# A change to a kernel

A Trainium2 kernel in raw Bass. Each change is traced through the code before it is run; then its result is given, and at the end why.

## The inputs

From the reference program:

~~~python
D_MODEL = 1024
BATCH = 1
SEQ = 128
DEPTH = 2
DEC_BATCH = 1
DEC_SEQ = 256
PAST_LEN = 128
GRID_W = 64
N_EVEN = (DEPTH + 1) // 2
N_ODD = DEPTH // 2
H_RET = 4
RET_DK = 128
RET_DV = 128
RET_W = H_RET * RET_DV
RET_CHUNK = 128
H_DIFF = 4
DIFF_QK = 64
DIFF_V = 128
DIFF_W = H_DIFF * DIFF_V
Q_BLOCK = 128
ROPE_BASE = 10000.0
HY_BANDS = 16
HY_EMB = 1 + 2 * HY_BANDS
HY_FH = 64
HY_DECAY_TARGET = 1e-2
HY_FAST = 0.3
HY_SLOW = 1.5
HY_SHIFT = 0.05
N_EXPERTS = 16
N_GROUPS = 4
TOP_K = 2
D_FF_EXPERT = 512
ALPHA = (2 * DEPTH) ** 0.25
BETA = (8 * DEPTH) ** -0.25
LN_EPS = 1e-5
kernel_name = 'hybrid_retention_diffattn_hyena_moe_diffusion_step'
~~~

The reference program's inputs, by name, type and shape:

~~~text
x_prompt: float32 [1, 128, 1024]
x_sample: float32 [1, 256, 1024]
cache_diff_k: float32 [1, 1, 128, 4, 128]
cache_diff_v: float32 [1, 1, 128, 4, 128]
state_ret_fwd: float32 [1, 1, 4, 128, 128]
state_ret_bwd: float32 [1, 1, 4, 128, 128]
c: float32 [1, 1024]
c_ctx: float32 [1024]
ada_w: float32 [2, 1024, 6144]
ada_b: float32 [2, 6144]
ln_w: float32 [2, 2, 1024]
ln_b: float32 [2, 2, 1024]
ev_w_in: float32 [1, 1024, 3584]
ev_w_out: float32 [1, 1024, 1024]
ret_decay_fwd: float32 [1, 4]
ret_decay_bwd: float32 [1, 4]
ret_gn_w: float32 [1, 512]
diff_lambda: float32 [1, 4, 64]
diff_subln_w: float32 [1, 128]
hy_w_in: float32 [1, 1024, 3072]
hy_conv_w: float32 [1, 3, 3072]
hy_conv_b: float32 [1, 3072]
hy_ffn_w1: float32 [1, 33, 64]
hy_ffn_b1: float32 [1, 64]
hy_ffn_w2: float32 [1, 64, 64]
hy_ffn_b2: float32 [1, 64]
hy_ffn_w3: float32 [1, 64, 2048]
hy_freq: float32 [1, 64]
hy_filter_bias: float32 [1, 1024]
hy_w_out: float32 [1, 1024, 1024]
router_w: float32 [1024, 16]
router_bias: float32 [16]
moe_w_gate: float32 [2, 16, 1024, 512]
moe_w_up: float32 [2, 16, 1024, 512]
moe_w_down: float32 [2, 16, 512, 1024]
~~~

## The kernel

This version passes the check below. Parts that the changes do not touch are left out, as marked.

~~~python
import math
from contextlib import ExitStack
import concourse.bass as bass
from concourse import mybir
import numpy as np
F32 = mybir.dt.float32
I32 = mybir.dt.int32
ACT = mybir.ActivationFunctionType
ALU = mybir.AluOpType
AX = mybir.AxisListType.X
P = 128
D = 1024
KT = D // P
NT = 3
T = NT * P
# ... lines 16 to 21 left out
BLK = 128
MAX_BLOCKS = NE + 2 * T // BLK
HY_T = 24
FH = 64
# ... lines 26 to 50 left out
def constants():
# ... lines 52 to 58 left out
    n_ctx, n_smp = 2 * CTX - 1, 2 * (T - CTX) - 1
# ... lines 60 to 93 left out
    for L in (CTX, T - CTX):
# ... lines 95 to 97 left out
        feats.append(np.concatenate([t, np.cos(ang), -np.sin(ang)], axis=-1).T)
        deltas = np.abs(np.linspace(math.log(1e-2) / 1.5, math.log(1e-2) / 0.3, D, dtype=np.float32)).astype(np.float64)
        wins.append(np.exp(-t * deltas[None, :]) + 0.05)
    feats = np.concatenate(feats, axis=1)
    win = np.concatenate(wins, axis=0)
    return {k: np.ascontiguousarray(v, dtype=np.float32) for k, v in
            dict(c_keep=keep, c_mix=mix, c_dft=dft, c_feat=feats, c_win=win).items()}
def trunk_program(nc, a, out):
    ctx = ExitStack()
    with ctx:
        def sb(name, shape, dt=F32):
            return ctx.enter_context(nc.sbuf_tensor(name, shape, dt))
        def sem(name):
            return ctx.enter_context(nc.semaphore(name))
        ring = sb("ring", [P, RING, CHUNK])
        x = sb("x", [P, NT, D])
        hT = sb("hT", [P, KT, T])
# ... lines 115 to 119 left out
        bank = [ctx.enter_context(nc.psum_tensor(f"bank{i}", [P, 512], F32))[:, :] for i in range(8)]
        slots = nc.dram_tensor("slot_rows", [(MAX_BLOCKS + 2) * BLK, D], F32).ap()
        gates = nc.dram_tensor("gate_rows", [2, 2, 2, D], F32).ap()
        def at(off, *dims, rows=P, src=arena):
            n = math.prod(dims)
            v = src[0:rows, off:off + n]
            if len(dims) == 2:
                return v.rearrange("p (a b) -> p a b", b=dims[1])
            if len(dims) == 3:
                return v.rearrange("p (a b c) -> p a b c", b=dims[1], c=dims[2])
            return v
        top = [0]
        def tiny(*dims, rows=P):
            off = top[0]
            top[0] += math.prod(dims)
            return at(off, *dims, rows=rows, src=small)
# ... lines 136 to 139 left out
        hf = hT[:, :, :].rearrange("p k t -> p (k t)")
# ... lines 141 to 158 left out
        hy_cols = tiny(104)
        ffn_cols = tiny(3, rows=FH)
        ada_bias = at(0, 6 * D, rows=2)
        mod_rows = [at(6144, 6 * D, rows=2), ada_bias]
        cond_rows = at(18432, P, rows=16)
        hy_rows = at(18560, P, rows=104)
        proj = at(0, NT, EV_CHUNKS, 512)
        QR, KR, VR, GR, QD, KD, VD = range(EV_CHUNKS)
        mixc = at(12288, M_N)
        qdT = at(10752, H, T)
        kdT = at(12288, H, T)
# ... lines 170 to 177 left out
        zeros = at(18432, D, rows=BLK)
        decay_bwd = s1[:, 0]
        qrT = at(0, H, T, src=hf)
        krT = at(1536, H, T, src=hf)
        rope_tmp = at(0, 512, src=xf)
        qxi = at(0, 4, H, P, src=xf)
        kz23 = at(2048, 2, 512, src=xf)
        ck_raw = at(2560, 512, src=xf)
        probs = at(0, 2, 2, 384, src=xf)
        adiff = at(1536, 2, 384, src=xf)
        adT = at(2304, 2, 384, src=xf)
        h_tok = at(0, NT, D)
        slot_in = at(3072, D, rows=BLK)
        slot_inT = at(4096, KT, BLK)
        silu_g = at(5120, FT * BLK)
        act_T = at(5632, FT, BLK)
        yT = at(6144, KT, BLK)
        slot_out = at(7168, D, rows=BLK)
        picked = at(8192, NT, 2, D)
# ... lines 197 to 207 stand in the diff
        arg = at(16384, T, rows=FH)
        turns = at(16768, T, rows=FH)
        sinT = at(19072, T, rows=FH)
        w1 = at(9216, FH, rows=EMB)
        w2 = at(9344, FH, rows=FH)
        LN_AT = [(0, 4096), (14336, None), (6144, 10240), (14336, None)]
        R0 = 9000
        def rt(k, *dims):
            return at(R0 + 48 * k, *dims)
        score, sel, selm, eq, oh0, oh1, mask, soff = [rt(k, NT, NE) for k in range(8)]
        hi2, lo2 = rt(8, NT * NG, 2), rt(9, NT * NG, 2)
        m1, m2, gs, pen = [at(R0 + 480 + 12 * k, NT * NG) for k in range(4)]
# ... lines 220 to 235 left out
        ring_full = [sem(f"ring_full{s}") for s in range(RING)]
        const_in, x_in, mix_in, hy_in_s, adab_in = [sem(n) for n in ("const_in", "x_in", "mix_in", "hy_in", "adab_in")]
        mixc_in, ck_in = sem("mixc_in"), sem("ck_in")
        act_chain, dve_chain = sem("act_chain"), sem("dve_chain")
        cond_act, condT_mm, condT_rdy = sem("cond_act"), sem("condT_mm"), sem("condT_ready")
        ada_mm, mod_row, modT_mm, modT_rdy = sem("ada_mm"), sem("mod_row"), sem("modT_mm"), sem("modT_ready")
        gate_out = sem("gate_out")
        xT_mm, hT_act, hT_dve = sem("xT_mm"), sem("hT_act"), sem("hT_dve")
        lg_rdy, tab_act, tab_dve = sem("lg_ready"), sem("tab_act"), sem("tab_dve")
        proj_mm, proj_act, proj_dve = sem("proj_mm"), sem("proj_act"), sem("proj_dve")
        qkT_mm, qkT_act, qkT_dve = sem("qkT_mm"), sem("qkT_act"), sem("qkT_dve")
        rsc_mm, rsc_dve, kz_dve, kv_mm, kv_act, kv_dve = [sem(n) for n in (
            "rsc_mm", "rsc_dve", "kz_dve", "kv_mm", "kv_act", "kv_dve")]
        ret_mm, ret_var, ret_sd, ret_dve = [sem(n) for n in ("ret_mm", "ret_var", "ret_sd", "ret_dve")]
        dsc_mm, dmax, dexp, dcomb, daT_mm, daT, dpv_mm = [sem(n) for n in (
            "dsc_mm", "dmax", "dexp", "dcomb", "daT_mm", "daT", "dpv_mm")]
        att_ss, att_sd, att_dve = sem("att_ss"), sem("att_sd"), sem("att_dve")
        cT_mm, cT_act, cT_dve = sem("cT_mm"), sem("cT_act"), sem("cT_dve")
        mix_mm = [sem("mix_mm0"), sem("mix_mm1")]
# ... lines 255 to 262 stand in the diff
            "row_in", "rowT_mm", "rowT", "gate_mm", "silu", "up_mm", "act", "down_mm", "downT", "back_mm",
            "slot_evac", "slot_stored")} for layer in range(2)]
        fmm, farg, fsin = sem("filter_mm"), sem("filter_arg"), sem("filter_sin")
        hyc_mm, hyc = sem("hycols_mm"), sem("hycols")
        hy_mm, hy_act, hy_dve = sem("hy_mm"), sem("hy_act"), sem("hy_dve")
        w3_in, win_in, dft_in = sem("w3_in"), sem("win_in"), sem("dft_in")
        tap_mm, tap_dve, sp_mm, sp_act, ut_mm, ut_act, us_mm, us_dve, inv_mm, inv_dve = [sem(n) for n in (
            "tap_mm", "tap_dve", "spec_mm", "spec_act", "ut_mm", "ut_act", "us_mm", "us_dve", "inv_mm", "inv_dve")]
        lnrow_in = sem("lnrow_in")
        gathered = [sem(f"gathered{t}") for t in range(NT)]
        out_done = sem("out_done")
        idle_set = sem("idle_set")
        router_in = sem("router_in")
        first_in = sem("first_in")
        x_out = sem("x_out")
        OUT_DMAS = 4
        def cols(w, c):
            return w[:, c * 512:(c + 1) * 512].rearrange("(k p) n -> p k n", p=P)
        def chunk_src(n):
            if n < EVIN:
                return cols(a["ada_w"][0], n)
# ... lines 284 to 292 left out
        def used(n):
# ... lines 294 to 301 left out
            if n < HYOUT:
                return hy_mm, 4 * (n - HYIN + 1)
# ... lines 304 to 310 left out
        def expert_weights(sp, layer, e, s):
            for j, name in enumerate(("moe_w_gate", "moe_w_up", "moe_w_down")):
                src = a[name][layer].rearrange("e d f -> (e d) f")
                rows = D if j < 2 else 512
                src = src[bass.ds(e * rows, rows), :].rearrange("(k p) n -> p k n", p=P)
                dst = slot8(s + j) if j < 2 else slot4(s + j)
                sp.dma_start(dst, src).then_inc(ring_full[(s + j) % RING], 16)
        block = ctx.enter_context(nc.Block())
        def counter(eng, name, value):
            reg = eng.alloc_register(name)
            eng.reg_mov(reg, value)
            return reg
        def wait_counted(eng, semaphore, reg, step):
            eng.wait_ge(semaphore, reg)
            eng.reg_add(reg, reg, step)
        def ln_rows(pool, n):
            off = LN_AT[n][0]
            l, s = n // 2, n % 2
            g = at(off, 2, D)
            pool.wait_ge(gate_out, 16 * 4 * (l + 1))
            for group in range(2):
                pool.dma_start(g[:, group, :], gates[l, s, group:group + 1, :].to_broadcast([P, D])).then_inc(lnrow_in, 16)
            pool.dma_start(at(off + 2 * D, D), a["ln_w"][l, s:s + 1, :].to_broadcast([P, D])).then_inc(lnrow_in, 16)
            pool.dma_start(at(off + 3 * D, D), a["ln_b"][l, s:s + 1, :].to_broadcast([P, D])).then_inc(lnrow_in, 16)
        def ln_sum(n, t):
            r = LN_AT[n][1]
            return picked[:, t, 0, :] if r is None else at(r + t * D, D)
        def pool_ln(pool, n):
            b = at(LN_AT[n][0] + 3 * D, D)
            pool.wait_ge(ln_w, NT * n + 1)
            pool.tensor_tensor(x[:, 0, :], ln_sum(n, 0), b, ALU.add).then_inc(x_rdy, 1)
        def pool_gates(pool, l):
            pool.wait_ge(mod_row, 12 * (l + 1))
            for s in range(2):
                for group in range(2):
                    c = 2 * D + 3 * D * s
                    pool.dma_start(gates[l, s, group:group + 1, :], mod_rows[l][group:group + 1, c:c + D]).then_inc(gate_out, 16)
# ... lines 348 to 355 stand in the diff
                for t in range(NT):
                    pool.indirect_dma_start(slots[:, :], bass.IndirectOffsetOnAxis(ap=idx[:, r * NT + t:r * NT + t + 1], axis=0),
                                            h_tok[:, t, :], None).then_inc(scattered, 16)
            pool.wait_ge(scattered, 16 * 6 * (l + 1))
            pool.wait_ge(table_rdy, l + 1)
            blocks = pool.value_load(table[0:1, NE:NE + 1], min_val=NE, max_val=MAX_BLOCKS)
            pool.dma_start(slot_in, slots[BLK:2 * BLK, :]).then_inc(S["row_in"], 16)
            with pool.Fori(1, blocks + 1) as b:
                pool.wait_ge(S["rowT_mm"], b)
                pool.dma_start(slot_in, slots[bass.ds(b * BLK + BLK, BLK), :]).then_inc(S["row_in"], 16)
            pool.wait_ge(S["row_in"], blocks * 16 + 16)
            pool.wait_ge(S["slot_stored"], blocks * 16 + 32)
            pool.wait_ge(S["rowT"], blocks + 1)
            pool.tensor_tensor(idle, wsel[:, 0, 0:1], wsel[:, 0, 0:1], ALU.add).then_inc(idle_set, 1)
            pool.wait_ge(idle_set, l + 1)
            for t in range(NT):
                for r in range(2):
# ... lines 373 to 390 stand in the diff
        def pe_ada(pe, l):
            if l == 0:
                pe.wait_ge(cond_act, 1)
                pe.transpose(bank[7][:, 0:16], cond_rows, ident[0:16, 0:16]).then_inc(condT_mm, 1)
                pe.wait_ge(condT_rdy, 1)
            cT = condT.rearrange("p (g k) -> p k g", g=2)
            for c in range(12):
                n = (ADA0, ADA1)[l] + c
                pe.wait_ge(*full(n))
                if c >= 2:
                    pe.wait_ge(mod_row, 12 * l + c - 1)
# ... lines 402 to 411 left out
        def pe_mod_columns(pe, l, c):
            if c in (4, 5, 10, 11):
                return
            pe.wait_ge(mod_row, 12 * l + c + 1)
# ... lines 416 to 443 left out
        def pe_mixer(pe):
# ... lines 445 to 487 left out
            def scores(u):
                t, h = divmod(u, H)
                if u >= 2:
                    pe.wait_ge(dexp, u - 1)
                for r in range(2):
# ... lines 493 to 496 left out
                    else:
                        pe.matmul(b[:, 0:2 * P], q, kdT[64 * r:64 * r + 64, h, P:T], start=True, stop=True)
# ... lines 499 to 508 left out
            def values(u):
                t, h = divmod(u, H)
# ... lines 511 to 525 left out
            for k in range(KT):
                for t in range(NT):
                    src = proj[:, t, QR if k < 4 else QD, (k % 4) * P:(k % 4 + 1) * P]
                    last = pe.transpose(bank[k][:, t * P:(t + 1) * P], src, ident)
# ... lines 530 to 533 left out
        def pe_output(pe, n0, src, done):
            for half in range(2):
                pe.wait_ge(*full(n0 + half))
                for t in range(NT):
                    for k in range(KT):
                        last = pe.matmul(bank[2 * t + half], src[:, k, t * P:(t + 1) * P], slot8(n0 + half)[:, k, :],
                                         start=k == 0, stop=k == KT - 1)
                    last.then_inc(done, 1)
        def pe_moe(pe, l, first):
# ... lines 543 to 549 left out
                    last = pe.matmul(bank[7][:, t * NE:(t + 1) * NE], hT[:, k, t * P:(t + 1) * P], router_w[:, k, :],
                                     start=k == 0, stop=k == KT - 1)
            last.then_inc(rlog_mm, 1)
            for u in range(6):
                t, half = divmod(u, 2)
                for j in range(4):
                    last = pe.transpose(bank[u][:, j * P:(j + 1) * P], hT[:, 4 * half + j, t * P:(t + 1) * P], ident)
                last.then_inc(htok_mm, 1)
            pe.wait_ge(mask_rdy, l + 1)
            for t in range(NT):
                for s in range(t + 1):
                    pe.matmul(bank[6][:, t * NE:(t + 1) * NE], tri if s == t else ones, mask[:, s, :], start=s == 0, stop=s == t)
# ... lines 562 to 569 stand in the diff
                for k in range(KT):
                    last = pe.transpose(bank[0 if k < 4 else 7][:, k % 4 * BLK:(k % 4 + 1) * BLK], slot_in[:, k * P:(k + 1) * P],
                                        ident[0:BLK, 0:BLK])
                last.then_inc(S["rowT_mm"], 1)
            def block_of_expert(b, s):
                pe.wait_ge(S["rowT"], b + 1)
                for w, bk, done in ((slot8(s), bank[1], "gate_mm"), (slot8(s + 1), bank[2], "up_mm")):
                    for f in range(FT):
                        for k in range(KT):
                            last = pe.matmul(bk[:, f * BLK:(f + 1) * BLK], w[:, k, f * P:(f + 1) * P], slot_inT[:, k, :],
                                             start=k == 0, stop=k == KT - 1)
                    last.then_inc(S[done], 1)
# ... lines 582 to 612 left out
        def pe_hyena(pe):
            pe.wait_ge(dft_in, 16 * 4)
            pe.matmul(bank[7][0:FH, 0:T], w1, feat, start=True, stop=True).then_inc(fmm, 1)
            pe.wait_ge(hT_act, 4 * 3)
            pe.wait_ge(hT_dve, 4 * 3)
            for c in range(HY_T):
                n = HYIN + c // 4
                pe.wait_ge(*full(n))
                if c >= 3:
                    pe.wait_ge(hy_dve, c - 2)
                if c == 3:
                    pe.wait_ge(fsin, 1)
                    pe.matmul(bank[7][0:FH, 0:T], w2, sinT, start=True, stop=True).then_inc(fmm, 1)
                for k in range(KT):
                    last = pe.matmul(bank[c % 3][:, 0:T], slot8(n)[:, k, (c % 4) * P:(c % 4 + 1) * P], hT[:, k, :],
                                     start=k == 0, stop=k == KT - 1)
# ... lines 629 to 672 stand in the diff
                    for i in range(4):
                        comp, m = divmod(i, 2)
                        o = 256 + (comp * 2 + m) * 256
                        last = pe.matmul(b[:, P:T], spec[:, comp, 1 + m, js], dft[:, o:o + 256], start=i == 0, stop=i == 3)
# ... lines 677 to 682 stand in the diff
                last_dft[0] = pe.matmul(o, dft[:, comp * P:(comp + 1) * P], src[:, 0, :], start=True, stop=True)
                return
            for t in range(2):
                off = 256 + (comp * 2 + t) * 256 + (m - 1) * P
                last_dft[0] = pe.matmul(o, dft[:, off:off + P], src[:, 1 + t, :], start=t == 0, stop=t == 1)
        KZ = [(proj[:, 1, KD, :], 0), (proj[:, 2, KD, :], 0), (kz23[:, 0, :], 1), (kz23[:, 1, :], 2)]
        MIX_DMAS = 3
        ZERO_STEP = 6
        ZERO_DMAS = (MAX_BLOCKS + 2) // ZERO_STEP
        CONST_ALL = 16 * 6
        def chain(eng, s, count):
            def link(ins):
                count[0] += 1
                ins.then_inc(s, 1)
                eng.wait_ge(s, count[0])
            return link
        def filter_sine(act, i):
            act.wait_ge(farg, i + 1)
            act.activation(sinT, arg, ACT.Sin).then_inc(fsin, 1)
        def hy_dst(c):
            return x0T[:, c, :] if c < 8 else ufT[:, c - 8, :] if c < 16 else vT[:, c % 2, :]
# ... lines 704 to 706 left out
        def act_modulate(act, m):
            scale, shift = mod_cols(m)
            act.wait_ge(modT_rdy, m // 2 + 1)
            for k in range(0, KT, 2):
                act.wait_ge(xT_mm, KT * m + k + 1)
                for g, ts in enumerate((slice(0, P), slice(P, T))):
                    last = act.activation(hT[:, k, ts], bank[3 + k % 4][:, ts], ACT.Identity, bias=shift(k, g), scale=scale(k, g))
                last.then_inc(hT_act, 1)
        def dve_modulate(dve, m):
            scale, shift = mod_cols(m)
            for k in range(1, KT, 2):
                dve.wait_ge(xT_mm, KT * m + k + 1)
                for g, ts in enumerate((slice(0, P), slice(P, T))):
                    last = dve.tensor_scalar(hT[:, k, ts], bank[3 + k % 4][:, ts], scale(k, g), shift(k, g), ALU.mult, ALU.add)
                last.then_inc(hT_dve, 1)
        def act_ln(act, n):
            if n == 1:
                act_ada(act, 0)
                act_ada(act, 1)
            if n % 2:
                for t in range(NT):
                    act.wait_ge(gathered[t], 32 * (n // 2 + 1))
                    act.activation(ln_sum(n, t), ln_sum(n, t), ACT.Copy, scale=wsel[:, 0, t:t + 1]).then_inc(ln_first, 1)
            if n == 1:
                act_ada(act, 2)
            for t in range(NT):
                if n == 1 and t == 2:
                    act_ada(act, 3)
                act.wait_ge(ln_var, NT * n + t + 1)
                act.activation(sd[:, t:t + 1], mv[:, t, 1:2], ACT.Sqrt, bias=eps_col, scale=1.0).then_inc(ln_sd, 1)
            for t in range(NT):
# ... lines 738 to 745 stand in the diff
            def total(t):
                r = ln_sum(n, t)
                gt = g[:, 0 if t == 0 else 1, :]
                if n % 2 == 0:
                    done = mix_mm[n // 2]
                    dve.wait_ge(done, NT + t + 1)
                    for half in range(2):
                        hs = slice(half * 512, half * 512 + 512)
                        last = dve.tensor_tensor(r[:, hs], bank[2 * t + half], gt[:, hs], ALU.mult)
                    last.then_inc(ln_in, 1)
                else:
                    dve.wait_ge(gathered[t], 32 * (n // 2 + 1))
# ... lines 758 to 778 left out
                dve.wait_ge(x_again, 32)
            total(0)
            total(1)
            inverse(0)
            total(2)
            inverse(1)
            weigh(0)
            inverse(2)
            weigh(1)
            weigh(2)
        def act_moe(act, l):
# ... lines 790 to 798 stand in the diff
            def store_before(b):
                act.wait_ge(S["slot_stored"], b * 16 + 16)
                act.wait_ge(S["back_mm"], b + 1)
                for half in range(2):
                    act.activation(slot_out[:, half * 512:half * 512 + 512], bank[5 + half][0:BLK, :], ACT.Copy).then_inc(S["slot_evac"], 1)
                act.wait_ge(S["slot_evac"], b * 2 + 2)
                act.dma_start(slots[bass.ds(b * BLK, BLK), :], slot_out).then_inc(S["slot_stored"], 16)
            with act.Fori(0, blocks) as b:
                act.wait_ge(S["gate_mm"], b + 1)
                act.activation(silu_g, bank[1][:, 0:FT * BLK], ACT.Silu).then_inc(S["silu"], 1)
                store_before(b)
                for half in range(2):
                    act.wait_ge(S["down_mm"], b * 2 + half + 1)
                    act.activation(yT[:, 4 * half:4 * half + 4, :].rearrange("p k s -> p (k s)"), bank[3 + half][:, 0:4 * BLK],
                                   ACT.Copy).then_inc(S["downT"], 1)
            if l == 0:
                act.wait_ge(S["rowT"], blocks + 1)
                act.dma_start(ada_bias, a["ada_b"][1:2, :].to_broadcast([2, 6 * D])).then_inc(adab_in, 16)
            store_before(blocks)
        def dve_moe(dve, link, l):
            S = MS[l]
            dve.wait_ge(rscore, l + 1)
# ... lines 821 to 830 left out
            def first_max(o, src, key, n):
                link(dve.tensor_reduce(rmx, src, AX, ALU.max))
                mb = rmx.rearrange("p (t o) -> p t o", o=1).to_broadcast([P, NT, n])
                link(dve.tensor_tensor(o, src, mb, ALU.is_equal))
# ... lines 835 to 841 left out
            link(dve.tensor_tensor(selm.rearrange("p t (g q) -> p (t g) q", q=4), s4,
                                   pen.rearrange("p (g o) -> p g o", o=1).to_broadcast([P, NT * NG, 4]), ALU.add))
            key = keep[:, K_KEYE:K_KEYE + NE]
            first_max(oh0, selm, key, NE)
            link(dve.scalar_tensor_tensor(selm, oh0, -BIG, selm, ALU.mult, ALU.add))
            first_max(oh1, selm, key, NE)
            dve.tensor_tensor(mask, oh0, oh1, ALU.add).then_inc(mask_rdy, 1)
            for r, oh in enumerate((oh0, oh1)):
                link(dve.tensor_tensor(eq, oh, score, ALU.mult))
                link(dve.tensor_reduce(wsel[:, r, :], eq, AX, ALU.add))
            link(dve.tensor_tensor(wsel[:, 2, :], wsel[:, 0, :], wsel[:, 1, :], ALU.add))
# ... lines 853 to 861 stand in the diff
            for m in range(2, T // BLK):
                link(dve.scalar_tensor_tensor(nblk[:, 0, :], tot, float(m * BLK), nblk[:, 0, :], ALU.is_gt, ALU.add))
            cur, nxt = 0, 1
            for step in (1, 2, 4, 8):
                dve.tensor_copy(nblk[:, nxt, 0:step], nblk[:, cur, 0:step])
                link(dve.tensor_tensor(nblk[:, nxt, step:NE], nblk[:, cur, step:NE], nblk[:, cur, 0:NE - step], ALU.add))
                cur, nxt = nxt, cur
            dve.memset(base[:, 0:1], 0.0)
            link(dve.tensor_copy(base[:, 1:NE + 1], nblk[:, cur, :]))
            dve.tensor_copy(table[0:1, :], base[0:1, :]).then_inc(table_rdy, 1)
            b3 = base[:, 0:NE].rearrange("p (o e) -> p o e", o=1).to_broadcast([P, NT, NE])
# ... lines 873 to 883 left out
            dve.wait_ge(S["rowT_mm"], 1)
            dve.tensor_copy(flat[:, 0:half], bank[0][:, 0:half])
            dve.tensor_copy(flat[:, half:], bank[7][:, 0:half]).then_inc(S["rowT"], 1)
            with dve.Fori(0, blocks) as b:
                dve.wait_ge(S["up_mm"], b + 1)
                dve.wait_ge(S["silu"], b + 1)
                dve.tensor_tensor(act_T.rearrange("p f s -> p (f s)"), silu_g, bank[2][:, 0:FT * BLK], ALU.mult).then_inc(S["act"], 1)
                dve.wait_ge(S["rowT_mm"], b + 2)
                dve.tensor_copy(flat[:, 0:half], bank[0][:, 0:half])
                dve.tensor_copy(flat[:, half:], bank[7][:, 0:half]).then_inc(S["rowT"], 1)
        def dve_ada(dve, link, l):
# ... lines 895 to 901 stand in the diff
                dve.wait_ge(ada_mm, 12 * l + c + 1)
                cs = slice(c * 512, c * 512 + 512)
                dve.tensor_tensor(mod_rows[l][:, cs], bank[c % 2][0:2, :], ada_bias[:, cs], ALU.add).then_inc(mod_row, 1)
            dve.wait_ge(modT_mm, 8 * (l + 1))
            cols2 = bank[2][:, 0:96].rearrange("p (c g) -> p c g", g=2)
            for s in range(2):
                dve.tensor_copy(modT[:, 24 * s:24 * s + 8, :], cols2[:, 24 * s:24 * s + 8, :])
# ... lines 909 to 916 stand in the diff
                             (cond_rows[8:16, :], a["c"][0].rearrange("(k p) -> k p", p=P)), (keep[:, :], a["c_keep"])):
                sp.dma_start(dst, src).then_inc(first_in, 16)
            sp.dma_start(ada_bias, a["ada_b"][0:1, :].to_broadcast([2, 6 * D])).then_inc(first_in, 16)
            def load(n):
                if n >= RING:
                    before = n - RING
                    if MOE0 <= before < ADA1:
                        expert_through(0, (before - MOE0) // 3)
                    else:
                        sp.wait_ge(*used(before))
                sp.dma_start(slot8(n), chunk_src(n)).then_inc(ring_full[n % RING], 16)
# ... lines 928 to 952 left out
        def gpsimd_program(pool):
# ... lines 954 to 963 left out
            rows = slots.rearrange("(b r) n -> r b n", r=BLK)
            for b in range(0, MAX_BLOCKS + 2, ZERO_STEP):
                pool.dma_start(rows[:, b:b + ZERO_STEP, :],
                               zeros.rearrange("p (o n) -> p o n", o=1).to_broadcast([BLK, ZERO_STEP, D])).then_inc(zeroed, 16)
# ... lines 968 to 980 left out
            pool.wait_ge(cT_mm, KT)
            pool.wait_ge(out_done, 16 * 4)
            ln_rows(pool, 0)
            pool_ln(pool, 0)
            ln_rows(pool, 1)
            pool_moe(pool, 0)
            pool_ln(pool, 1)
            pool.wait_ge(x_rdy, 2 * NT)
            pool.dma_start(dft, a["c_dft"]).then_inc(dft_in, 16)
            pool.dma_start(feat, a["c_feat"]).then_inc(dft_in, 16)
            pool_gates(pool, 1)
# ... lines 992 to 1000 stand in the diff
            pool.wait_ge(x_rdy, 9)
            ln_rows(pool, 3)
            pool_moe(pool, 1)
            pool_ln(pool, 3)
        @block.tensor
        def tensor_program(pe):
            pe.wait_ge(first_in, 16 * 4)
            pe_ada(pe, 0)
            pe.wait_ge(hy_in_s, 16 * 5)
            pe.transpose(bank[7][:, 128:232], hy_rows, ident[0:104, 0:104]).then_inc(hyc_mm, 1)
            pe.wait_ge(x_in, 32)
# ... lines 1012 to 1024 left out
        def scalar_program(act):
# ... lines 1026 to 1037 left out
            for dst, src in one_dma:
                act.dma_start(dst, src).then_inc(const_in, 16)
# ... lines 1040 to 1061 left out
            for c in range(EV_CHUNKS):
                for t in range(1 if c in ROPED else NT):
                    act.wait_ge(proj_mm, NT * c + t + 1)
                    act.activation(proj[:, t, c, :], bank[3 * (c % 2) + t], ACT.Silu if c == GR else ACT.Copy).then_inc(proj_act, 1)
            for u in range(0, 17, 2):
                act.wait_ge(qkT_mm, u + 1)
                if u < 16:
                    act.activation(QKT[u // 4][1][:, u % 4, :], bank[u % 8][:, 0:T], ACT.Copy).then_inc(qkT_act, 1)
                else:
                    act.activation(ckT.rearrange("p h t -> p (h t)"), bank[0], ACT.Copy).then_inc(qkT_act, 1)
            for s in range(2):
                act.wait_ge(kv_mm, s + 1)
                act.wait_ge(zeroed, 16 * ZERO_DMAS)
                act.activation(s_out[:, s].rearrange("p h e -> p (h e)"), bank[3 + s], ACT.Copy).then_inc(kv_act, 1)
# ... lines 1076 to 1090 left out
            for u in range(12):
# ... lines 1092 to 1097 left out
                act.activation(adT[:, u % 2, 0:n], bank[4][:, 0:n], ACT.Copy).then_inc(daT, 1)
# ... lines 1099 to 1101 left out
            for k in range(0, KT, 2):
                act.wait_ge(cT_mm, k + 1)
                act.activation(hT[:, k, :], bank[k][:, 0:T], ACT.Copy).then_inc(cT_act, 1)
# ... lines 1105 to 1110 left out
            for c in range(HY_T):
                if c == 3:
                    filter_sine(act, 1)
                act.wait_ge(hy_mm, c + 1)
                if c == 0:
                    act.wait_ge(hyc, 1)
                if c >= 18:
                    act.wait_ge(hy_dve, c - 1)
                act.activation(hy_dst(c), bank[c % 3][:, 0:T], ACT.Identity, bias=hy_cols[:, 72 + c:73 + c],
                               scale=hy_cols[:, 24 + c:25 + c]).then_inc(hy_act, 1)
            for half in range(2):
                for t in range(NT):
                    act.wait_ge(ut_mm, NT * half + t + 1)
                    act.activation(u_tok[:, t, :], bank[4 + t], ACT.Copy).then_inc(ut_act, 1)
                for m in range(NT):
                    for comp in range(2):
                        act.wait_ge(sp_mm, 2 * (NT * half + m) + comp + 1)
                        act.activation(spec[:, comp, m, :], bank[2 + comp], ACT.Copy, scale=keep[:, K_WF + m:K_WF + m + 1]).then_inc(sp_act, 1)
# ... lines 1129 to 1133 left out
        def vector_program(dve):
# ... lines 1135 to 1140 left out
            dve.tensor_copy(hy_cols, bank[7][:, 128:232]).then_inc(hyc, 1)
# ... lines 1142 to 1156 left out
            lm = at(0, 2, 64, src=xf)
# ... lines 1158 to 1160 left out
            dve.tensor_tensor(lg, lgt[:, 3, :], is0, ALU.subtract).then_inc(lg_rdy, 1)
            dve.wait_ge(tab_act, 3)
            link(dve.scalar_tensor_tensor(lam[:, 0:1], lam[:, 3:4], -LAM_INIT, lam[:, 2:3], ALU.add, ALU.subtract))
# ... lines 1164 to 1169 left out
            for c in ROPED:
                heads, cc, ss, w = (H, M_RC, M_RS, 128) if c in (QR, KR) else (2 * H, M_DC, M_DS, 64)
                q = w // 4
                for t in (1, 2):
                    dve.wait_ge(proj_mm, NT * c + t + 1)
                    src, dst = bank[3 * (c % 2) + t], proj[:, t, c, :]
                    cos = mixc[:, cc + (t - 1) * w:cc + t * w].rearrange("p (o n) -> p o n", o=1).to_broadcast([P, heads, w])
                    dve.tensor_tensor(rope_tmp.rearrange("p (h n) -> p h n", n=w), src.rearrange("p (h n) -> p h n", n=w), cos, ALU.mult)
                    s5 = src.rearrange("p (h a two q) -> p h a two q", a=2, two=2, q=q)
# ... lines 1179 to 1186 left out
            for u in range(1, 16, 2):
                dve.wait_ge(qkT_mm, u + 1)
                dve.tensor_copy(QKT[u // 4][1][:, u % 4, :], bank[u % 8][:, 0:T]).then_inc(qkT_dve, 1)
# ... lines 1190 to 1208 left out
            for t in range(NT):
# ... lines 1210 to 1219 left out
                for h in range(H):
                    last = dve.tensor_scalar(proj[:, t, QR, h * P:(h + 1) * P], b[:, h * P:(h + 1) * P], hmv[:, t, h, 0:1],
                                             hrs[:, t, h:h + 1], ALU.subtract, ALU.mult)
# ... lines 1223 to 1258 left out
            for t in range(NT):
                dve.wait_ge(att_sd, t + 1)
                link(dve.reciprocal(hrs[:, t, :], hsd_[:, t, :]))
                for h in range(H):
                    hs = slice(h * P, (h + 1) * P)
                    last = dve.scalar_tensor_tensor(proj[:, t, QD, hs], bank[5 + t][:, hs], hrs[:, t, h:h + 1], subln, ALU.mult, ALU.mult)
                last.then_inc(att_dve, 1)
            for k in range(1, KT, 2):
                dve.wait_ge(cT_mm, k + 1)
                dve.tensor_copy(hT[:, k, :], bank[k][:, 0:T]).then_inc(cT_dve, 1)
# ... lines 1269 to 1275 left out
            def filter_argument(i):
# ... lines 1277 to 1279 left out
                link(dve.tensor_scalar(arg, bank[7][0:FH, 0:T], ffn_cols[:, 1 + i:2 + i], ffn_cols[:, 0:1], ALU.add, ALU.mult))
                link(dve.tensor_scalar(turns, arg, 1 / (2 * math.pi), ROUND, ALU.mult, ALU.add))
                link(dve.tensor_scalar(turns, turns, ROUND, None, ALU.subtract))
# ... lines 1283 to 1285 left out
            filter_argument(0)
            for c in range(HY_T):
                if c == 3:
                    filter_argument(1)
                dve.wait_ge(hy_act, c + 1)
                d, s = hy_dst(c), bank[c % 3]
                w0, w2_ = hy_cols[:, c:c + 1], hy_cols[:, 48 + c:49 + c]
                dve.scalar_tensor_tensor(d[:, 1:CTX], s[:, 0:CTX - 1], w0, d[:, 1:CTX], ALU.mult, ALU.add)
                link(dve.scalar_tensor_tensor(d[:, CTX + 1:T], s[:, CTX:T - 1], w0, d[:, CTX + 1:T], ALU.mult, ALU.add))
                dve.scalar_tensor_tensor(d[:, 0:CTX - 1], s[:, 1:CTX], w2_, d[:, 0:CTX - 1], ALU.mult, ALU.add)
                last = dve.scalar_tensor_tensor(d[:, CTX:T - 1], s[:, CTX + 1:T], w2_, d[:, CTX:T - 1], ALU.mult, ALU.add)
                if c >= 16:
# ... lines 1298 to 1335 stand in the diff
            dve_modulate(dve, 3)
            dve_moe(dve, link, 1)
            dve_ln(dve, link, 3)
_INS = ['x_prompt', 'x_sample', 'cache_diff_k', 'cache_diff_v', 'state_ret_fwd', 'state_ret_bwd', 'c', 'c_ctx',
        'ada_w', 'ada_b', 'ln_w', 'ln_b', 'ev_w_in', 'ev_w_out', 'ret_decay_fwd', 'ret_decay_bwd', 'ret_gn_w',
        'diff_lambda', 'diff_subln_w', 'hy_w_in', 'hy_conv_w', 'hy_conv_b', 'hy_ffn_w1', 'hy_ffn_b1', 'hy_ffn_w2',
        'hy_ffn_b2', 'hy_ffn_w3', 'hy_freq', 'hy_filter_bias', 'hy_w_out', 'router_w', 'router_bias',
        'moe_w_gate', 'moe_w_up', 'moe_w_down']
_OUTS = [(1, 128, 1024), (1, 256, 1024), (1, 1, 128, 4, 128), (1, 1, 128, 4, 128), (1, 1, 4, 128, 128), (1, 1, 4, 128, 128)]
def kernel(**inputs):
    import concourse.bacc as _bacc
# ... lines 1347 to 1349 left out
    for name, value in [(n, inputs[n]) for n in _INS] + list(constants().items()):
        v = np.ascontiguousarray(value)
# ... lines 1352 to 1357 left out
~~~

## The check

Each version is built for the chip and then run in the instruction-level simulator with its race detector on. The run must end, and the outputs must be finite and agree with the reference within bounds. A version can fail by a data race, a semaphore race, a deadlock, NaN or inf, wrong values, a read of memory that it has not written, or a refusal by the build. The simulator fills memory that was never written with NaN and refuses most reads of bytes that still belong to an earlier tile.

## Change 1, to the kernel above

~~~diff
--- before.py
+++ after.py
@@ -197,11 +197,11 @@
         x0T = at(0, KT, T)
         ufT = at(3072, KT, T)
         u_tok = at(6144, NT, 512)
-        win = at(7680, NT, 512)
+        win = [at(7680, NT, 512), at(0, NT, 512, src=hf)]
         hsd = at(9216, 2, NT, 512)
         spec = at(12288, 2, NT, 512)
         prod = at(15360, 4, 512)
-        w3 = at(15360, 2, 512, rows=FH)
+        w3 = [at(12288, 2, 512, rows=FH), at(1536, 2, 512, rows=FH, src=hf)]
         vT = at(15360, 2, T)
         dft = at(17408, DFT_N)
         feat = at(18688, T, rows=EMB)
@@ -255,8 +255,7 @@
         ln_in, ln_var, ln_sd, ln_rstd, ln_nrm, ln_w, x_rdy = [sem(n) for n in (
             "ln_in", "ln_var", "ln_sd", "ln_rstd", "ln_nrm", "ln_w", "x_ready")]
         x_again = sem("x_again")
-        rlog_mm, rscore, htok_mm, htok_act, htok_dve = [sem(n) for n in (
-            "rlog_mm", "rscore", "htok_mm", "htok_act", "htok_dve")]
+        rlog_mm, rscore, htok_mm, htok_act = [sem(n) for n in ("rlog_mm", "rscore", "htok_mm", "htok_act")]
         mask_rdy, pos_mm, table_rdy, idx_rdy, zero_rdy, zeroed, scattered, ln_first = [sem(n) for n in (
             "mask_ready", "pos_mm", "table_ready", "idx_ready", "zero_ready", "zeroed", "scattered", "rows_scaled")]
         MS = [{n: sem(f"{n}_{layer}") for n in (
@@ -348,8 +347,7 @@
         def pool_moe(pool, l):
             S = MS[l]
             pool.wait_ge(idx_rdy, 2 * (l + 1))
-            pool.wait_ge(htok_act, 3 * (l + 1))
-            pool.wait_ge(htok_dve, 3 * (l + 1))
+            pool.wait_ge(htok_act, 6 * (l + 1))
             if l == 0:
                 pool.wait_ge(zeroed, 16 * ZERO_DMAS)
             for r in range(2):
@@ -373,18 +371,17 @@
                     pool.indirect_dma_start(picked[:, t, r, :], None, slots[:, :],
                                             bass.IndirectOffsetOnAxis(ap=idx[:, r * NT + t:r * NT + t + 1], axis=0)).then_inc(gathered[t], 16)
         def hy_half_loads(pool, half):
-            if half:
-                pool.wait_ge(us_dve, 3)
             for k in range(2):
-                pool.dma_start(w3[:, k, :], a["hy_ffn_w3"][0][:, k * D + half * 512:k * D + half * 512 + 512]).then_inc(w3_in, 16)
-            pool.dma_start(win, a["c_win"][:, half * 512:half * 512 + 512].rearrange("(t p) n -> p t n", p=P)).then_inc(win_in, 16)
+                pool.dma_start(w3[half][:, k, :], a["hy_ffn_w3"][0][:, k * D + half * 512:k * D + half * 512 + 512]).then_inc(w3_in, 16)
+            pool.dma_start(win[half], a["c_win"][:, half * 512:half * 512 + 512].rearrange("(t p) n -> p t n", p=P)).then_inc(win_in, 16)
         ROPED = (QR, KR, QD, KD)
         def act_proj_count(c):
             return sum(1 if k in ROPED else NT for k in range(c + 1))
         def dve_proj_count(c):
             return sum(2 if k in ROPED else 0 for k in range(c + 1))
+        SCALAR_CHUNKS = 8
         def bias_by_matmul(l, c):
-            return l == 1 and c < 6
+            return l == 1 and c < SCALAR_CHUNKS
         def act_ada(act, c):
             act.wait_ge(ada_mm, 12 + c + 1)
             act.activation(mod_rows[1][:, c * 512:(c + 1) * 512], bank[c % 2][0:2, :], ACT.Copy).then_inc(mod_row, 1)
@@ -562,8 +559,7 @@
             for s in range(NT):
                 last = pe.matmul(bank[6][:, NT * NE:(NT + 1) * NE], ones, mask[:, s, :], start=s == 0, stop=s == NT - 1)
             last.then_inc(pos_mm, 1)
-            pe.wait_ge(htok_act, 3 * (l + 1))
-            pe.wait_ge(htok_dve, 3 * (l + 1))
+            pe.wait_ge(htok_act, 6 * (l + 1))
             pe.wait_ge(table_rdy, l + 1)
             def rows_to_channels():
                 wait_counted(pe, S["row_in"], rows_due, 16)
@@ -629,44 +625,57 @@
                 last.then_inc(hy_mm, 1)
             pe.wait_ge(hy_dve, HY_T)
             pe.wait_ge(fsin, 2)
-            for half in range(2):
-                pe.wait_ge(w3_in, 32 * (half + 1))
+            def taps(u):
+                pe.wait_ge(w3_in, 32 * (u // NT + 1))
+                for semaphore, value in tap_banks_read[u]:
+                    pe.wait_ge(semaphore, value)
+                for r in range(2):
+                    last = pe.matmul(bank[tap_bank(u) + r], sinT[:, u % NT * P:(u % NT + 1) * P], w3[u // NT][:, r, :],
+                                     start=True, stop=True)
+                last.then_inc(tap_mm, 1)
+            tap_banks_read = [[], [], [(tap_dve, 1)], [(us_dve, 2)], [(us_dve, 3), (inv_dve, 4)], [(tap_dve, 4)]]
+            def input_to_tokens(half):
+                if half:
+                    pe.wait_ge(ut_act, NT)
                 for t in range(NT):
-                    u = NT * half + t
-                    if u >= 1:
-                        pe.wait_ge(tap_dve, u)
-                    for r in range(2):
-                        last = pe.matmul(bank[r], sinT[:, t * P:(t + 1) * P], w3[:, r, :], start=True, stop=True)
-                    last.then_inc(tap_mm, 1)
-                for t in range(NT):
-                    if half:
-                        pe.wait_ge(inv_dve, 4)
                     for j in range(4):
                         last = pe.transpose(bank[4 + t][:, j * P:(j + 1) * P], ufT[:, 4 * half + j, t * P:(t + 1) * P], ident)
                     last.then_inc(ut_mm, 1)
+            taps(0)
+            taps(1)
+            input_to_tokens(0)
+            taps(2)
+            for half in range(2):
+                if half:
+                    taps(NT + 1)
+                    taps(NT + 2)
                 pe.wait_ge(tap_dve, NT * (half + 1))
                 for m in range(NT):
                     u = NT * half + m
-                    if u >= 1:
-                        pe.wait_ge(sp_act, 2 * u)
                     for comp in range(2):
+                        if u >= 1:
+                            pe.wait_ge(sp_act, 2 * (u - 1) + comp + 1)
                         pe_dft(pe, bank[2 + comp], hsd[:, comp], m, comp)
                         last_dft[0].then_inc(sp_mm, 1)
                 pe.wait_ge(ut_act, NT * (half + 1))
-                pe.wait_ge(sp_act, 2 * NT * (half + 1))
                 for m in range(NT):
                     u = NT * half + m
-                    if m >= 1:
-                        pe.wait_ge(us_dve, u)
+                    if m == 1:
+                        pe.wait_ge(sp_act, 2 * NT * (half + 1))
+                    if m == 2:
+                        pe.wait_ge(us_dve, u - 1)
                     for comp in range(2):
-                        pe_dft(pe, bank[comp], u_tok, m, comp)
+                        pe_dft(pe, bank[us_bank(m) + comp], u_tok, m, comp)
                     last_dft[0].then_inc(us_mm, 1)
+                if half == 0:
+                    input_to_tokens(1)
+                    taps(NT)
                 pe.wait_ge(us_dve, NT * (half + 1))
                 for j in range(4):
                     u = 4 * half + j
                     if u >= 2:
                         pe.wait_ge(inv_dve, u - 1)
-                    b = bank[2 + u % 2]
+                    b = bank[inv_bank(u)]
                     js = slice(j * P, (j + 1) * P)
                     pe.matmul(b[:, 0:P], spec[:, 0, 0, js], dft[:, 0:P], start=True, stop=False)
                     pe.matmul(b[:, 0:P], spec[:, 1, 0, js], dft[:, P:2 * P], start=False, stop=True)
@@ -677,6 +686,12 @@
                     last.then_inc(inv_mm, 1)
             pe.wait_ge(inv_dve, KT)
             pe_output(pe, HYOUT, x0T, mix_mm[1])
+        def tap_bank(u):
+            return 2 * (u % 2)
+        def us_bank(m):
+            return 2 * (m % 2)
+        def inv_bank(u):
+            return 0 if u % 2 else 7
         last_dft = [None]
         def pe_dft(pe, o, src, m, comp):
             if m == 0:
@@ -738,8 +753,8 @@
                 act.wait_ge(ln_rstd, NT * n + t + 1)
                 act.activation(ln_sum(n, t), ln_sum(n, t), ACT.Identity, bias=nmr[:, t:t + 1], scale=rstd[:, t:t + 1]).then_inc(ln_nrm, 1)
             if n == 1:
-                act_ada(act, 4)
-                act_ada(act, 5)
+                for c in range(4, SCALAR_CHUNKS):
+                    act_ada(act, c)
         def dve_ln(dve, link, n):
             off = LN_AT[n][0]
             g, w, b = at(off, 2, D), at(off + 2 * D, D), at(off + 3 * D, D)
@@ -790,9 +805,9 @@
             S = MS[l]
             act.wait_ge(rlog_mm, l + 1)
             act.activation(score.rearrange("p t e -> p (t e)"), bank[7][:, 0:NT * NE], ACT.Sigmoid).then_inc(rscore, 1)
-            for u in range(0, 6, 2):
+            for u in range(6):
                 act.wait_ge(htok_mm, 6 * l + u + 1)
-                act.activation(h_tok[:, u // 2, 0:512], bank[u], ACT.Copy).then_inc(htok_act, 1)
+                act.activation(h_tok[:, u // 2, (u % 2) * 512:(u % 2) * 512 + 512], bank[u], ACT.Copy).then_inc(htok_act, 1)
             act.wait_ge(table_rdy, l + 1)
             act.sem_inc(S["slot_stored"], 16)
             blocks = act.value_load(table[0:1, NE:NE + 1], min_val=NE, max_val=MAX_BLOCKS)
@@ -853,9 +868,6 @@
             link(dve.reciprocal(wsel[:, 2, :], wsel[:, 2, :]))
             for r in range(2):
                 link(dve.tensor_tensor(wsel[:, r, :], wsel[:, r, :], wsel[:, 2, :], ALU.mult))
-            for u in range(1, 6, 2):
-                dve.wait_ge(htok_mm, 6 * l + u + 1)
-                dve.tensor_copy(h_tok[:, u // 2, 512:1024], bank[u]).then_inc(htok_dve, 1)
             dve.wait_ge(pos_mm, l + 1)
             tot = bank[6][:, NT * NE:(NT + 1) * NE]
             link(dve.tensor_scalar(nblk[:, 0, :], tot, float(BLK), 1.0, ALU.is_gt, ALU.add))
@@ -895,7 +907,7 @@
             dve.wait_ge(first_in, 16 * 4)
             if l == 1:
                 dve.wait_ge(adab_in, 16)
-                dve.wait_ge(mod_row, 12 + 6)
+                dve.wait_ge(mod_row, 12 + SCALAR_CHUNKS)
             for c in range(12):
                 if bias_by_matmul(l, c):
                     continue
@@ -909,8 +921,6 @@
                 last = dve.tensor_scalar(modT[:, 24 * s + 8:24 * s + 16, :], cols2[:, 24 * s + 8:24 * s + 16, :], 1.0, None, ALU.add)
             last.then_inc(modT_rdy, 1)
             dve.wait_ge(modT_rdy, l + 1)
-        def prod_tap(t):
-            return prod[:, 2 + t % 2, :]
         @block.sync
         def _(sp):
             for dst, src in ((cond_rows[0:8, :], a["c_ctx"].rearrange("(k p) -> k p", p=P)),
@@ -992,9 +1002,9 @@
             pool.wait_ge(gate_out, 16 * 8)
             pool.dma_start(w1, a["hy_ffn_w1"][0]).then_inc(dft_in, 16)
             pool.dma_start(w2, a["hy_ffn_w2"][0]).then_inc(dft_in, 16)
-            pool.wait_ge(hy_dve, HY_T)
-            for half in range(2):
-                hy_half_loads(pool, half)
+            hy_half_loads(pool, 0)
+            pool.wait_ge(hy_mm, HY_T)
+            hy_half_loads(pool, 1)
             pool.wait_ge(inv_mm, KT)
             ln_rows(pool, 2)
             pool_ln(pool, 2)
@@ -1298,38 +1308,45 @@
                     link(last)
                     last = dve.tensor_tensor(ufT[:, c - 16, :], ufT[:, c - 16, :], d, ALU.mult)
                 last.then_inc(hy_dve, 1)
+            def window_taps(u):
+                half, t = divmod(u, NT)
+                dve.wait_ge(win_in, 16 * (half + 1))
+                dve.wait_ge(tap_mm, u + 1)
+                if u == NT:
+                    dve.wait_ge(sp_mm, 2 * NT)
+                f, b, tmp = hsd[:, 0, t, :], hsd[:, 1, t, :], prod[:, 2 + t % 2, :]
+                dve.tensor_tensor(tmp, bank[tap_bank(u)], win[half][:, t, :], ALU.mult)
+                link(dve.tensor_tensor(b, bank[tap_bank(u) + 1], win[half][:, t, :], ALU.mult))
+                if t < 2:
+                    link(dve.memset(b[0:1, :], 0.0))
+                link(dve.tensor_tensor(f, tmp, b, ALU.add))
+                dve.tensor_tensor(b, tmp, b, ALU.subtract).then_inc(tap_dve, 1)
+            for u in range(NT):
+                window_taps(u)
             for half in range(2):
-                dve.wait_ge(win_in, 16 * (half + 1))
-                for t in range(NT):
-                    u = NT * half + t
-                    dve.wait_ge(tap_mm, u + 1)
-                    if half and t == 0:
-                        dve.wait_ge(sp_mm, 2 * NT)
-                    f, b = hsd[:, 0, t, :], hsd[:, 1, t, :]
-                    tmp = prod_tap(t)
-                    dve.tensor_tensor(tmp, bank[0], win[:, t, :], ALU.mult)
-                    link(dve.tensor_tensor(b, bank[1], win[:, t, :], ALU.mult))
-                    if t < 2:
-                        link(dve.memset(b[0:1, :], 0.0))
-                    link(dve.tensor_tensor(f, tmp, b, ALU.add))
-                    dve.tensor_tensor(b, tmp, b, ALU.subtract).then_inc(tap_dve, 1)
+                if half:
+                    window_taps(NT + 1)
+                    window_taps(NT + 2)
                 for m in range(NT):
                     u = NT * half + m
                     dve.wait_ge(us_mm, u + 1)
+                    ur, us = bank[us_bank(m)], bank[us_bank(m) + 1]
                     hr, hs = spec[:, 0, m, :], spec[:, 1, m, :]
                     if m == 0:
                         dve.wait_ge(sp_act, 2 * NT * (half + 1))
-                    dve.tensor_tensor(prod[:, 0, :], bank[0], hr, ALU.mult)
-                    dve.tensor_tensor(prod[:, 1, :], bank[1], hs, ALU.mult)
-                    dve.tensor_tensor(prod[:, 2, :], bank[0], hs, ALU.mult)
-                    link(dve.tensor_tensor(prod[:, 3, :], bank[1], hr, ALU.mult))
+                    dve.tensor_tensor(prod[:, 0, :], ur, hr, ALU.mult)
+                    dve.tensor_tensor(prod[:, 1, :], us, hs, ALU.mult)
+                    dve.tensor_tensor(prod[:, 2, :], ur, hs, ALU.mult)
+                    link(dve.tensor_tensor(prod[:, 3, :], us, hr, ALU.mult))
                     dve.tensor_tensor(hr, prod[:, 0, :], prod[:, 1, :], ALU.subtract)
                     dve.tensor_tensor(hs, prod[:, 2, :], prod[:, 3, :], ALU.add).then_inc(us_dve, 1)
                     dve.wait_ge(us_dve, u + 1)
+                if half == 0:
+                    window_taps(NT)
                 for j in range(4):
                     k = 4 * half + j
                     dve.wait_ge(inv_mm, k + 1)
-                    link(dve.scalar_tensor_tensor(ufT[:, k, :], ufT[:, k, :], hy_cols[:, 96 + k:97 + k], bank[2 + k % 2][:, 0:T],
+                    link(dve.scalar_tensor_tensor(ufT[:, k, :], ufT[:, k, :], hy_cols[:, 96 + k:97 + k], bank[inv_bank(k)][:, 0:T],
                                                   ALU.mult, ALU.add))
                     dve.tensor_tensor(x0T[:, k, :], x0T[:, k, :], ufT[:, k, :], ALU.mult).then_inc(inv_dve, 1)
             dve_ln(dve, link, 2)
~~~

### Trace

1. The diff, hunk by hunk.
 - Layout: `win` becomes two buffers, arena 7680..9216 and `hf` 0..1536. `w3` becomes arena 12288..13312 and `hf` 1536..2560.
 - Semaphores and `pool_moe`: `htok_dve` goes and `htok_act` now counts to 6 per layer.
 - `hy_half_loads`: the `us_dve` wait goes and the DMAs use the per-half buffers.
 - `SCALAR_CHUNKS = 8` replaces 6.
 - `pe_moe`: waits `htok_act` 6.
 - `pe_hyena`: `taps`, `input_to_tokens`, and new bank rotations 0/1, 2/3 and 7/0.
 - `act_ln`: chunks 4..7.
 - `act_moe`: six copies. `dve_moe`: three copies removed.
 - `dve_ada`: waits `12 + SCALAR_CHUNKS`.
 - `prod_tap` is removed.
 - `gpsimd_program`: half 0 is loaded with no wait on the convolution, half 1 after `hy_mm` 24.
 - `vector_program`: `window_taps` and the new banks.

2. MoE copies. ACT waits `6 * l + u + 1` for u = 0..5 and writes `h_tok` halves 0..511 and 512..1023 from banks 0..5. PE and Pool both wait `6 * (l + 1)`, that is 6 and then 12. The removed VectorE copies took their own `htok_mm` waits with them, and no printed wait on `htok_dve` remains. The PE transposes that feed ACT do not depend on the positions VectorE computes, so no cycle appears. Closed.

3. Adaptation chunks. ACT increments `mod_row` for c = 0..7, reaching 20. VectorE waits for 20 and then handles c = 8..11, because `bias_by_matmul` skips the rest. PE at c waits `12 + c - 1`: for c = 8 that is 19, given by ACT's chunk 6, which freed bank 0. ACT and VectorE both increment, but VectorE starts only after all eight ACT increments. The PE lines that form the bias are left out; the printed predicate covers chunks 6 and 7 as it does 0..5.

4. Space of the early half-0 load. Do 7680..9216 and 12288..13312 still have readers when it is issued? `picked` covers 8192..14336, and `ln_sum(1, 2)` is exactly 12288..13312. Pool has passed `pool.wait_ge(x_rdy, 2 * NT)`, after layer norm 1. `slot_out` at 7168..8192 was stored before `slot_stored` let Pool go on. `mod_rows[1]` is 0..6144. The convolution uses `x0T`, `ufT`, `vT` at 15360..16128, the filter weights `w1` and `w2` at 9216..9408 and the filter scratch above 16384, so it does not touch either buffer. Closed on the printed lines.

5. Space of half 1. `hf` aliases `hT`, read by the 24 projection groups. `pool.wait_ge(hy_mm, HY_T)` comes after the last of those matmuls, so 0..2560 of `hf` is free. The later `hT` writer is modulation 3, behind layer norm 2. `spec` overwrites `w3[0]` only after `sp_mm` 1; PE gives that after `taps(2)`, and the Trainium skill states that matmuls complete in program order. Closed.

6. PSUM banks. Taps 0..5 use 0/1, 2/3, 0/1, 2/3, 0/1, 2/3.
 - `taps(2)` waits `tap_dve` 1.
 - The spectra take 2/3 after `tap_dve` 3.
 - In half 0, us m = 0 uses 0/1. m = 1 uses 2/3 after `sp_act` 6, and m = 2 uses 0/1 after `us_dve` 1.
 - `taps(3)` waits `us_dve` 2, which frees 2/3.
 - Inverse units 0..3 use 7, 0, 7, 0; unit 1 comes after `us_dve` 3, which frees bank 0. `u >= 2` waits `u - 1`, freeing the bank used two units earlier.
 - `taps(4)` waits `us_dve` 3 and `inv_dve` 4, freeing 0/1. `taps(5)` waits `tap_dve` 4, freeing 2/3.
 - Half 1 repeats this after `tap_dve` 6. Bank 7's filter results are finished at `fsin` 2.
 No collision found.

7. Deadlock over the reordering. VectorE runs windows 0..2, us 0..2, window 3, inverse 0..3, windows 4 and 5, us 3..5, inverse 4..7. PE offers taps 0..2, spectra, us 0..2, tokens 1, `taps(3)`, inverse 0..3, taps 4 and 5. Each wait is on an earlier item of the other list. ACT's half-1 token copies wait `ut_mm` 4, which PE gives after the half-0 readers of `u_tok`. Window 3 rewrites `hsd` after `sp_mm` 6. No cycle.

8. Load semaphores. Both halves still increment the same `w3_in` and `win_in`. Half 0 adds 2 × 16 to `w3_in` and 16 to `win_in`; half 1 adds the same. PE waits `w3_in` at `32 * (u // NT + 1)`: 32 for u = 0, 1, 2. VectorE waits `win_in` at 16 for half 0. Can half 1's DMAs be in flight at those waits?

9. The removed guard was `pool.wait_ge(us_dve, 3)`. It put half 1's issue after VectorE had finished with half 0, hence after both first waits. The new guard is:
 `hy_half_loads(pool, 0)`
 `pool.wait_ge(hy_mm, HY_T)`
 `hy_half_loads(pool, 1)`
 `hy_mm` 24 is raised by the last projection matmul, which needs ring weights, `hT`, `hy_dve` and the filter sine. In the printed lines it depends on neither `w3_in` nor `win_in`. PE's wait at 32 follows `hy_dve` 24 and `fsin` 2, also after `hy_mm` 24. So Pool may issue half 1 before PE tests 32 and before VectorE tests 16, with nothing requiring half 0 to have landed.

10. Does queue order rescue it? All six DMAs come from Pool. The Trainium skill's DMA page says that DMAs through one engine or queue are not ordered in completion, and that with two in flight on one semaphore the later one's early increments can fill an earlier wait, so each in-flight buffer needs its own. Concretely, `w3_in` can read 32 with early increments of half 1's k = 0 counted in while half 0's k = 1 has not fully landed. `taps(0)` then reads `w3[0][:, 1, :]` early. Likewise `win_in` can reach 16 with early increments of `win[1]` counted in while `win[0]` is unfinished. No Pool wait on `w3_in` or `win_in` stands between the two calls.

11. Is the long gap enough? Half 0 is issued before the 24 projection chunks, so in simulated time it normally lands first and values would be right. That is timing, not a dependency. A detector that follows orderings sees a wait at 32 which different increments can meet. The kernel's separate `gathered[t]` semaphores avoid this pattern for gathers consumed one by one.

12. Weighing. Banks, aliases, counts and progress close. The fault is the shared `w3_in`, first met at PE's `taps(0)`, with `win_in` the same at VectorE's first window. The unordered reads of `w3[0]` and `win[0]` follow from it and are secondary. The forecast is a semaphore race; the remaining doubt is whether the detector treats one Pool queue's DMAs as ordered.

Verdict before the run: it fails with a semaphore race (chance of passing: 20 in 100).

### Result

The version failed with a semaphore race.

~~~text
SemaphoreRace: DVE (I-4490) waits for semaphore $213 win_in >= 16, which can be met by Pool (I-535) (incremented it to 16) and also by Pool (I-539) (incremented it to 32): on hardware the wait may pass after either.
~~~

## Trying a fix

Steps 8 to 10 found it: the message shows VectorE's `win_in` wait for 16 met by Pool's I-535 or I-539, likely the two window loads. The printed `w3_in` wait for 32 has the same slip. Pool must see both half-0 totals before issuing half 1.

~~~diff
--- before.py
+++ after.py
@@ -1005,4 +1005,6 @@
             hy_half_loads(pool, 0)
             pool.wait_ge(hy_mm, HY_T)
+            pool.wait_ge(w3_in, 32)
+            pool.wait_ge(win_in, 16)
             hy_half_loads(pool, 1)
             pool.wait_ge(inv_mm, KT)
~~~

Half 1's increments now come after the half-0 increments that the waits for 32 and 16 count, so they can no longer meet those waits in their place. Half 0's three DMAs depend on nothing behind the new waits, so no cycle arises, and half 0 is still loaded early. The remaining risk is a second fault, in the reused banks or the early buffers, that the first one hid; the printed orderings show none. Chance of passing: 87 in 100.

The patched version passed the check.

The run confirms that the two added Pool waits remove the race, and the check reports no second fault behind it; the patched version was not run on a chip. The patch cures the fault, but it gives up having both halves' loads in flight together. A semaphore per half, as with `gathered[t]`, would keep that overlap. No run tested either wait alone.

## Why change 1 failed

The rule comes from the message and from the Trainium skill's DMA page: while a later DMA on the same semaphore may be in flight, a wait at less than the joint count does not show which load has landed. The later increments are safe when they are ordered after the wait, or after the increments that it counted. Before the change, `pool.wait_ge(us_dve, 3)` gave the first of these orders.

On a chip the wait could pass with `win[0]` incomplete, so harm is possible by that page; the long gap before the wait makes it unlikely, and it was not run.

The trace in hindsight. The forecast of a semaphore race was right. Steps 8 to 10 decided it, and their account of the shared counts holds. Step 12 ranked `w3_in` at `taps(0)` first, with `win_in` the same at VectorE's first window; the message names `win_in`, and whether `w3_in` alone would also be reported was not run. The patched version orders both.

The result settles the doubt whether one Pool queue's DMAs count as ordered: for these two increments they do not. The passing run reports no fault in what steps 2 to 7 checked. Step 3 rested partly on the left-out PE bias lines. Step 9's "finished with half 0" is too wide: `us_dve` 3 ends half 0's windows and products, while its inverse units came later.

To carry over. When a load is moved earlier by dropping a wait on its consumer, check whether that wait also kept a later DMA's increments from meeting an earlier wait on the same semaphore. If it did, give each set of loads waited for together its own semaphore, waited to the set's full count, or let the issuing engine wait for the first set's full count before it issues the next, or keep the later loads ordered after the earlier set's wait in some other way.
